# A change to a kernel

A Trainium2 kernel in raw Bass. Each change is traced through the code before it is run; then its result is given, and at the end why.

## The inputs

From the reference program:

~~~python
D_MODEL = 1024
BATCH = 1
SEQ = 256
DEPTH = 1
D_PLE = 256
D_MIX = D_MODEL
S5_WIDTH = D_MIX // 2
S5_GROUP = 16
S5_GROUPS = S5_WIDTH // S5_GROUP
S5_STATE = 64
RWKV_WIDTH = D_MIX - S5_WIDTH
RWKV_HEAD = 64
RWKV_HEADS = RWKV_WIDTH // RWKV_HEAD
D_IN = S5_WIDTH + 3 * RWKV_WIDTH
DECAY_LORA = 64
ICLR_LORA = 64
GATE_LORA = 128
RWKV_GN_EPS = 64e-5
N_EXPERTS = 32
TOP_K = 4
D_FF = D_MODEL
SWIGLU_LIMIT = 7.0
SWIGLU_ALPHA = 1.702
MOE_BLOCK = 256
RMS_EPS = 1e-6
LAMBDA_RE_MAX = -1e-4
kernel_name = 'hybrid_s5_rwkv7_moe_ple_layer'
~~~

The reference program's inputs, by name, type and shape:

~~~text
x: float32 [1, 256, 1024]
p: float32 [1, 1, 256, 256]
norm_mix_g: float32 [1, 1024]
w_in: float32 [1, 1024, 2048]
s5_lam_re: float32 [1, 32, 64]
s5_lam_im: float32 [1, 32, 64]
s5_log_dt: float32 [1, 32]
s5_b_re: float32 [1, 32, 64, 16]
s5_b_im: float32 [1, 32, 64, 16]
s5_c_re: float32 [1, 32, 16, 64]
s5_c_im: float32 [1, 32, 16, 64]
s5_d: float32 [1, 512]
s5_w_glu: float32 [1, 512, 512]
rwkv_mu_rkv: float32 [1, 3, 512]
rwkv_mu_wag: float32 [1, 3, 1024]
rwkv_w0: float32 [1, 512]
rwkv_w1: float32 [1, 1024, 64]
rwkv_w2: float32 [1, 64, 512]
rwkv_a0: float32 [1, 512]
rwkv_a1: float32 [1, 1024, 64]
rwkv_a2: float32 [1, 64, 512]
rwkv_g1: float32 [1, 1024, 128]
rwkv_g2: float32 [1, 128, 512]
rwkv_k_k: float32 [1, 512]
rwkv_k_a: float32 [1, 512]
rwkv_r_k: float32 [1, 8, 64]
rwkv_ln_w: float32 [1, 512]
rwkv_ln_b: float32 [1, 512]
w_out: float32 [1, 1024, 1024]
norm_moe_g: float32 [1, 1024]
router_w: float32 [1, 1024, 32]
router_b: float32 [1, 32]
exp_w_gate: float32 [1, 32, 1024, 1024]
exp_b_gate: float32 [1, 32, 1024]
exp_w_up: float32 [1, 32, 1024, 1024]
exp_b_up: float32 [1, 32, 1024]
exp_w_down: float32 [1, 32, 1024, 1024]
exp_b_down: float32 [1, 32, 1024]
norm_ple_g: float32 [1, 1024]
ple_w_proj: float32 [1, 256, 1024]
ple_w_gate: float32 [1, 1024, 1024]
final_norm_g: float32 [1024]
~~~

## The kernel

This version passes the check below. Parts that the changes do not touch are left out, as marked.

~~~python
from contextlib import ExitStack
import numpy as np
import concourse.bass as bass
from concourse import mybir
P = 128
T = 256
D = 1024
KD = D // P
W = 512
FT = W // P
TT = T // P
CH = 64
# ... lines 13 to 15 left out
E = 32
TOPK = 4
SLOTS = 64
MAX_PASS = T // SLOTS
GROUP = 4
RUN = 4
NC = 3 * KD // RUN
QUAD = 4
RING = (0, 4, 8, 12, 16, 20, 33, 43)
NSLOT = len(RING)
SLOT = RUN * 1024
UNIT = 1024
ARENA = 47
# ... lines 29 to 32 left out
I32 = mybir.dt.int32
# ... lines 34 to 42 left out
C_ID, C_ONES, C_TRI, C_HEAD, C_IOTA = 0, 128, 256, 384, 512
# ... lines 44 to 48 left out
C_PICK = C_E32 + E
NCONST = C_PICK + E
PARAMS = {}
# ... lines 52 to 56 left out
NPARAM = sum(c for _, c in PARAMS.values())
# ... lines 58 to 77 left out
def layer(nc, io):
    with ExitStack() as ctx:
        def sb(name, shape, dt=F32):
            return ctx.enter_context(nc.sbuf_tensor(name, shape, dt))
        def sem(name):
            return ctx.enter_context(nc.semaphore(name))
        arena = sb("arena", [P, ARENA * UNIT])
        con = sb("con", [P, NCONST])
        par = sb("par", [P, NPARAM + 2])
# ... lines 87 to 96 left out
        banks = [ctx.enter_context(nc.psum_tensor(f"bank{i}", [P, 512], F32)) for i in range(8)]
        def un(i, n=1):
            return arena[:, i * UNIT:(i + n) * UNIT]
# ... lines 100 to 103 left out
        def prm(name):
            a, n = PARAMS[name]
            return par[:, a:a + n]
        ident = con[:, C_ID:C_ID + P]
# ... lines 108 to 110 left out
        xw, xa, xg = feat(37, 2), feat(39, 2), feat(41, 2)
# ... lines 112 to 129 left out
        root, ones_early = un(24)[:, 0:T], un(24)[:, 512:512 + P]
# ... lines 131 to 136 left out
        at, bh, kh, rt = feat(31), feat(42), feat(5), feat(37)
# ... lines 138 to 144 left out
        x_tok, x2 = (un(a, 2).rearrange("p (t d) -> p t d", d=D) for a in (26, 31))
        wout = [un(8 + 2 * c, 2).rearrange("p (k n) -> p k n", n=D) for c in range(4)]
        ring = [un(a, RUN).rearrange("p (k n) -> p k n", n=D) for a in RING]
# ... lines 148 to 150 left out
        sg, xc = cc.rearrange("p m n -> p (m n)"), rec[:, 0:D // 2]
        router = un(41)[:, 0:KD * E].rearrange("p (k e) -> p k e", k=KD)
        x2T = [feat(25 + 3 * (k // 4))[:, k % 4, :] for k in range(KD)]
        logits = [banks[6][:, 0:E], banks[7][:, 0:E]]
        ssq, inv = small[:, 0:TT], small[:, TT:2 * TT]
        rbias = bb[:, 0, 0:E]
# ... lines 157 to 159 left out
        extra = [un(a) for a in (24, 25, 26, 29)]
        bias_rest, bias_parts = (un(34), un(46)), un(39).bitcast(BF16).rearrange("p (m d) -> p m d", m=2)
        bias_down = un(42)[:, 0:D // 2]
        def by_run(row):
            return row.rearrange("p (c k m) -> p c m k", k=GROUP, m=P)
        def plain(row):
            return row.rearrange("p (c m k) -> p c m k", k=GROUP, m=P)
# ... lines 167 to 184 left out
        p_in = sem("p_in")
        bias_in = sem("bias_in")
        extra_in = sem("extra_in")
        chunk_in = [sem(f"chunk_in{c}") for c in range(NSLOT)]
        def chain(eng, name):
            n = [0]
            def link(ins):
                n[0] += 1
                ins.then_inc(s[name], 1)
                eng.wait_ge(s[name], n[0])
            return link
        def mm(out, lhsT, rhs, start, stop):
            return nc.tensor.matmul(out, lhsT, rhs, start=start, stop=stop, skip_group_check=True)
# ... lines 198 to 203 left out
        SCORE_BANK = (4, 6, 0, 4, 6)
# ... lines 205 to 210 left out
        def ple_proj(n, bank):
            t, hf = n // 2, n % 2
# ... lines 213 to 218 left out
        def chunk_src(c, e):
            w = expert_weights[c // (KD // RUN)]
            k = RUN * (c % (KD // RUN))
            g = k // GROUP * GROUP
            rows = w[bass.ds(e, 1), g * P:(g + GROUP) * P, :].rearrange("o (p k) n -> p o k n", k=GROUP)
# ... lines 224 to 230 stand in the diff
                sp.dma_start(par[:, 0:NPARAM], io["params"]).then_inc(s["params_in"], 16)
                for hf in range(2):
                    sp.dma_start(xT[:, 4 * hf:4 * hf + 4, :], io["xT"].rearrange("(k p) t -> p k t", p=P)[:, 4 * hf:4 * hf + 4, :]).then_inc(xT_in[hf], 16)
                w = io["w_in"].rearrange("(k p) n -> p k n", p=P)
                for n, q in enumerate(order):
                    sp.dma_start(win[q][:, :, :], w[:, :, q * T:(q + 1) * T]).then_inc(win_in[q], 16)
                    if n == 1:
                        sp.dma_start(lora1[:, :, :], io["lora1"].rearrange("(k p) n -> p k n", p=P)).then_inc(s["lora_in"], 16)
                        sp.dma_start(lora2[:, :], io["lora2"]).then_inc(s["lora_in"], 16)
                        sp.dma_start(con[:, :], io["consts"]).then_inc(s["consts_in"], 16)
                sp.dma_start(wglu[:, :, :], io["w_glu"].rearrange("(k p) n -> p k n", p=P)).then_inc(s["glu_in"], 16)
# ... lines 242 to 253 left out
                for r in range(4):
                    hf = r % 2
# ... lines 256 to 266 left out
                sp.dma_start(wproj[:, :, :], io["ple_w_proj"].rearrange("(k p) n -> p k n", p=P)).then_inc(p_in, 16)
                sp.dma_start(x_tok[:, :, :], io["x"].rearrange("(t p) d -> p t d", p=P)).then_inc(s["x_in"], 16)
# ... lines 269 to 271 left out
                sp.dma_start(slot(1), chunk_src(1, 0)).then_inc(chunk_in[1], 16)
                sp.wait_ge(s["mix_rw_ready"], 2)
                for c in (6, 7):
                    sp.dma_start(slot(c), chunk_src(c % NC, 1)).then_inc(chunk_in[c], 16)
                sp.wait_ge(s["out_done"], 4)
                for c in (2, 3):
# ... lines 278 to 287 stand in the diff
                pool.dma_start(bb[:, 0, :], io["s5_b_re"]).then_inc(s["s5_in"], 16)
                pool.dma_start(bb[:, 1, :], io["s5_b_im"]).then_inc(s["s5_in"], 16)
                pool.dma_start(cc[:, 0, :], io["s5_c_re"]).then_inc(s["s5_in"], 16)
                pool.dma_start(cc[:, 1, :], io["s5_c_im"]).then_inc(s["s5_in"], 16)
                pool.wait_ge(s["proj_done"], at_place[0])
                nc.gpsimd.memset(EL, 1.0).then_inc(s["pool_set"], 1)
                pool.wait_ge(s["pool_set"], 1)
                nc.gpsimd.memset(EL[:, :, 0::CH], 0.0).then_inc(s["pool_set"], 1)
                pool.wait_ge(s["proj_done"], at_place[1])
                nc.gpsimd.memset(un(2, 2), 0.0).then_inc(s["pool_set"], 1)
            @block.scalar
            def _(act):
# ... lines 300 to 340 left out
                def lora_out(m):
                    dst, bias = ((lw, "w0"), (la, "a0"), (lg, None))[m]
# ... lines 343 to 458 left out
                for t in range(TT):
# ... lines 460 to 464 left out
                    A(yrs[:, :, o], banks[7].rearrange("p (f t) -> p f t", t=P), ACT.Sqrt,
                      bias=par[:, NPARAM + 1:NPARAM + 2], scale=1.0 / CH).then_inc(s["var_root"], 1)
                def x2_norm(t):
                    act.wait_ge(s["x2_ready"], 2 * t + 2)
                    link(A(spare_row, x2[:, t, :], ACT.Square, accum_out=ssq[:, t:t + 1]))
                    A(inv[:, t:t + 1], ssq[:, t:t + 1], ACT.Sqrt, bias=par[:, NPARAM:NPARAM + 1], scale=1.0 / D).then_inc(s["x2_root"], 1)
                def x2_turned(t, half):
                    act.wait_ge(s["x2_turned"], 2 * t + half + 1)
                    for k in range(4 * half, 4 * half + 4):
                        last = A(x2T[k][:, t * P:(t + 1) * P], banks[4 + half][:, (k % 4) * P:(k % 4 + 1) * P], ACT.Copy, scale=prm("g_moe")[:, k:k + 1])
                    last.then_inc(s["x2T_ready"], 1)
                x2_norm(0)
                x2_turned(0, 0)
                x2_turned(0, 1)
# ... lines 479 to 485 stand in the diff
                V = nc.vector
                tt, ts, stt = V.tensor_tensor, V.tensor_scalar, V.scalar_tensor_tensor
                def reduce_angle(dst, turns, arg):
                    link(ts(turns, arg, INV_2PI, ROUND, ALU.mult, ALU.add))
# ... lines 490 to 494 left out
                V.memset(par[:, NPARAM + 1:NPARAM + 2], 64e-5).then_inc(s["eps_ready"], 1)
# ... lines 496 to 779 left out
                def residual(n):
                    o = slice((n % 2) * 512, (n % 2 + 1) * 512)
                    dve.wait_ge(s["out_done"], n + 1)
                    tt(x2[:, n // 2, o], x_tok[:, n // 2, o], banks[OUT_BANK[n]][:, :], ALU.add).then_inc(s["x2_ready"], 1)
                residual(0)
                residual(1)
                residual(2)
                residual(3)
# ... lines 788 to 794 stand in the diff
                for _ in range(20):
                    mm(banks[0][:, 0:P], ones_early, ones_early, True, True)
                for k in range(KD):
                    pe.wait_ge(s["sq_ready"], k // 4 + 1)
                    last = mm(banks[7][:, 0:T], ones_early, sq[:, k, :], k == 0, k == KD - 1)
                last.then_inc(s["rms_summed"], 1)
                def project(n):
                    q = order[n]
                    pe.wait_ge(win_in[q], 32 if q in (2, 3, 6, 7) else 16)
                    if n >= 2:
                        pe.wait_ge(s["h_ready"], 1)
# ... lines 806 to 858 left out
                def s5_out(g):
# ... lines 860 to 865 left out
                    bank = banks[2 + g % 2]
# ... lines 867 to 1084 left out
                pe.wait_ge(s["x2_ready"], 4)
                turn_x2(1, 1).then_inc(s["x2_turned"], 1)
                pe.wait_ge(p_in, 48)
                ple_proj(2, banks[2]).then_inc(s["ple_done"], 1)
                for k in range(KD):
# ... lines 1090 to 1098 stand in the diff
        return arena[:, i * UNIT:(i + n) * UNIT]
    def prm(name):
        a, n = PARAMS[name]
        return par[:, a:a + n]
    ident = con[:, C_ID:C_ID + P]
    ones = con[:, C_ONES:C_ONES + P]
    tri = con[:, C_TRI:C_TRI + P]
    HF = D // 2
    y = un(40)[:, 0:HF]
    xg = un(40)[:, HF:2 * HF].rearrange("p (k s) -> p k s", k=KD)
    gt = un(41)[:, 0:HF]
    up = un(41)[:, HF:2 * HF]
    actT = un(42)[:, HF:2 * HF].rearrange("p (h k s) -> p k h s", h=2, k=4)
    gT = un(37)[:, 0:TT * P].rearrange("p (t m) -> p t m", t=TT)
    pg = un(37)[:, 256:512].rearrange("p (t m) -> p t m", t=TT)
    onehot = un(37)[:, 512:640].rearrange("p (t m) -> p t m", t=TT)
    pick = un(37)[:, 640:672].bitcast(BF16)
    lg = un(38)[:, 0:64].rearrange("p (t e) -> p t e", t=TT)
    gates = un(38)[:, 64:128].rearrange("p (t e) -> p t e", t=TT)
    mask = un(38)[:, 128:192].rearrange("p (t e) -> p t e", t=TT)
    rank = un(38)[:, 192:256].rearrange("p (t e) -> p t e", t=TT)
    top = un(38)[:, 256:272].rearrange("p (t e) -> p t e", t=TT)
    topi = un(38)[:, 272:288].bitcast(U32).rearrange("p (t e) -> p t e", t=TT)
    topf = un(38)[:, 288:304].rearrange("p (t e) -> p t e", t=TT)
    ex = un(38)[:, 304:320].rearrange("p (t e) -> p t e", t=TT)
    st = un(37)[:, 800:832]
    hot = un(38)[:, 512:512 + TT * TOPK * E].rearrange("p (t j e) -> p t j e", t=TT, j=TOPK)
    hotg = un(38)[:, 768:768 + TT * TOPK * E].rearrange("p (t j e) -> p t j e", t=TT, j=TOPK)
# ... lines 1127 to 1138 stand in the diff
        "y_ready", "scattered", "picked")}
    def mm(out, lhsT, rhs, start, stop):
        return nc.tensor.matmul(out, lhsT, rhs, start=start, stop=stop, skip_group_check=True)
    links = {}
    def chain(eng, name):
        n = links.setdefault(name, [0])
        def link(ins):
            n[0] += 1
            ins.then_inc(s[name], 1)
            eng.wait_ge(s[name], n[0])
        return link
    ple = [un(28 - n // 2)[:, (n % 2) * HF:(n % 2 + 1) * HF] for n in range(4)]
    PLE_ORDER = (2, 3, 0, 1)
    iota = con[:, C_IOTA:C_IOTA + P]
    GATE, UP, GAT, YB = banks[4], banks[5], banks[6], banks[7]
# ... lines 1154 to 1157 left out
    def route_scalar(act):
        copy_ple(act, 0)
        act.wait_ge(s["top_ready"], 1)
        for t in range(TT):
            last = nc.scalar.activation(ex[:, t, 0:4], top[:, t, 0:4], ACT.Exp, bias=st[:, 2 + t:3 + t], accum_out=st[:, 4 + t:5 + t])
        last.then_inc(s["exp_ready"], 1)
        copy_ple(act, 1)
        copy_ple(act, 2)
        move_gathered(act, 0)
        act.wait_ge(s["gates_turned"], 1)
        nc.scalar.activation(gatesT, banks[5][:, 0:P], ACT.Copy).then_inc(s["gatesT_ready"], 1)
    def one_hot(e):
        for t in range(TT):
            nc.vector.tensor_scalar(onehot[:, t, :], iota[:, 0:SLOTS], rank[:, t, bass.ds(e, 1)], inv[:, t:t + 1], ALU.is_equal, ALU.mult).then_inc(s["hot_ready"], 1)
    def gathered_times_gain():
        nc.vector.tensor_tensor(xg[:, :, :].rearrange("p (h k) s -> p k h s", h=2), GAT[:, :].rearrange("p (k h s) -> p k h s", h=2, k=4),
                                prm("g_moe_run").rearrange("p (h k) -> p k h", h=2)[:, :, :, None].to_broadcast([P, 4, 2, SLOTS]), ALU.mult).then_inc(s["xg_ready"], 1)
    def gather():
        for t in range(TT):
            for hf in range(2):
                last = mm(GAT[hf * 64:hf * 64 + 64, :], onehot[:, t, :], x2[:, t, hf * HF:(hf + 1) * HF], t == 0, t == TT - 1)
        last.then_inc(s["gathered"], 1)
    def move_gathered(act, n):
        act.wait_ge(s["gathered"], n + 1)
        nc.scalar.activation(by_run(xc), plain(GAT[:, :]), ACT.Copy).then_inc(s["moved"], 1)
    def turn_gathered(pe, n):
        pe.wait_ge(s["moved"], n + 1)
        for k in range(4):
            last = nc.tensor.transpose(GAT[:, k * P:(k + 1) * P], xc[:, k * P:(k + 1) * P], ident)
        last.then_inc(s["spread"], 1)
    def clear_expert_state(dve):
        V = nc.vector
# ... lines 1190 to 1193 left out
    def route_vector(dve):
        link = chain(dve, "dve")
        V = nc.vector
        tt, ts, stt = V.tensor_tensor, V.tensor_scalar, V.scalar_tensor_tensor
# ... lines 1198 to 1219 left out
        dve.wait_ge(s["exp_ready"], 1)
        link(V.reciprocal(st[:, 6:8], st[:, 4:6]))
        for t in range(TT):
            m = ts(ex[:, t, 0:TOPK], ex[:, t, 0:TOPK], st[:, 6 + t:7 + t], None, ALU.mult)
        link(m)
        link(tt(hotg[:, :, :, :], hot[:, :, :, :], ex[:, :, 0:TOPK][:, :, :, None].to_broadcast(every), ALU.mult))
        V.tensor_reduce(gates[:, :, :], hotg.rearrange("p t j e -> p t e j"), AX.X, ALU.add).then_inc(s["gates_ready"], 1)
        link(V.tensor_reduce(cnt[:, 0:1], banks[4][:, TT * E:TT * E + E], AX.X, ALU.max))
# ... lines 1228 to 1235 stand in the diff
    def route_tensor(pe):
        pe.wait_ge(mixer["x2_ready"], 4)
        ple_proj(3, banks[3]).then_inc(mixer["ple_done"], 1)
        ple_proj(0, banks[0]).then_inc(mixer["ple_done"], 1)
        pe.wait_ge(s["mask_ready"], 1)
        mm(banks[4][:, 0:32], tri, mask[:, 0, :], True, True)
        mm(banks[4][:, 32:64], ones, mask[:, 0, :], True, False)
        mm(banks[4][:, 32:64], tri, mask[:, 1, :], False, True)
        mm(banks[4][:, 64:96], ones, mask[:, 0, :], True, False)
# ... lines 1245 to 1258 stand in the diff
    def scatter():
        for t in range(TT):
            for hf in range(2):
# ... lines 1262 to 1505 stand in the diff
    return np.asarray(v).reshape(KD // GROUP, P, GROUP).transpose(0, 2, 1)
def lay_out(a):
    f = {k: np.asarray(v) for k, v in a.items()}
    o = {}
# ... lines 1510 to 1516 left out
    cols = dict(g_mix=f["norm_mix_g"], mu_w=mw[0], mu_a=mw[1], mu_g=mw[2], mu_r=mr[0], mu_k=mr[1], mu_v=mr[2],
                w0=f["rwkv_w0"], a0=f["rwkv_a0"], k_k=f["rwkv_k_k"], k_a=f["rwkv_k_a"], r_k=f["rwkv_r_k"],
                ln_w=f["rwkv_ln_w"], ln_b=f["rwkv_ln_b"], s5_d=f["s5_d"], g_moe=f["norm_moe_g"],
                g_ple=f["norm_ple_g"], g_moe_run=in_runs(f["norm_moe_g"]), lam_re=f["s5_lam_re"], lam_im=f["s5_lam_im"], log_dt=dt)
# ... lines 1521 to 1535 left out
def kernel(**inputs):
# ... lines 1537 to 1539 left out
    arrays, io = {}, {}
    for name, a in lay_out(inputs).items():
        a = np.ascontiguousarray(a)
        arrays["in_" + name] = a
        io[name] = nc.dram_tensor("in_" + name, a.shape, mybir.dt.from_np(a.dtype), kind="ExternalInput").ap()
    io["out"] = nc.dram_tensor("out_0", (T, D), F32, kind="ExternalOutput").ap()
# ... lines 1546 to 1548 left out
~~~

## The check

Each version is built for the chip and then run in the instruction-level simulator with its race detector on. The run must end, and the outputs must be finite and agree with the reference within bounds. A version can fail by a data race, a semaphore race, a deadlock, NaN or inf, wrong values, a read of memory that it has not written, or a refusal by the build. The simulator fills memory that was never written with NaN and refuses most reads of bytes that still belong to an earlier tile.

## Change 1, to the kernel above

~~~diff
--- before.py
+++ after.py
@@ -224,7 +224,8 @@
             return rows[:, :, k - g:k - g + RUN, :].rearrange("p o k n -> p (o k n)")
         def slot(c):
             return un(RING[c], RUN)
-        clear_expert_state, route_scalar, route_vector, route_tensor, rest = experts(nc, io, ctx, arena, con, par, banks, ring, slot, extra, sg, xc, chunk_in, extra_in, chunk_src, p_in, ple_proj, s, logits, inv, by_run, plain, x2, bias_parts, bias_down, rbias)
+        ahead = chunk_src(NSLOT % NC, 1)
+        clear_expert_state, rest_sync, rest_scalar, rest_vector, rest_tensor = experts(nc, io, ctx, arena, con, par, banks, ring, slot, ahead, extra, sg, xc, chunk_in, extra_in, chunk_src, p_in, ple_proj, s, logits, inv, by_run, plain, x2, bias_parts, bias_down, rbias)
         with nc.Block() as block:
             @block.sync
             def _(sp):
@@ -278,10 +279,8 @@
                     sp.dma_start(slot(c), chunk_src(c, 0)).then_inc(chunk_in[c], 16)
                 sp.wait_ge(s["logits_done"], 1)
                 sp.wait_ge(s["x2_root"], 2)
-                sp.wait_ge(s["ple_done"], 4)
-                ahead = chunk_src(NSLOT % NC, 1)
                 sp.dma_start(un(24, 3), ahead[:, 0:3 * D]).then_inc(extra_in, 16)
-                sp.dma_start(un(29), ahead[:, 3 * D:4 * D]).then_inc(extra_in, 16)
+                rest_sync(sp)
             @block.gpsimd
             def _(pool):
                 pool.wait_ge(win_in[order[0]], 16)
@@ -479,7 +478,7 @@
                 x2_turned(1, 0)
                 x2_turned(1, 1)
                 x2_norm(1)
-                route_scalar(act)
+                rest_scalar(act)
             @block.vector
             def _(dve):
                 link = chain(dve, "dve_chain")
@@ -788,7 +787,7 @@
                 for t in range(TT):
                     dve.wait_ge(s["x2_root"], t + 1)
                     link(V.reciprocal(inv[:, t:t + 1], inv[:, t:t + 1]))
-                route_vector(dve)
+                rest_vector(dve)
             @block.tensor
             def _(pe):
                 pe.wait_ge(s["eps_ready"], 1)
@@ -1090,9 +1089,8 @@
                     pe.wait_ge(s["x2T_ready"], 3 + k // 4)
                     last = mm(logits[1], x2T[k][:, P:T], router[:, k, :], k == 0, k == KD - 1)
                 last.then_inc(s["logits_done"], 1)
-                route_tensor(pe)
-        rest()
-def experts(nc, io, ctx, arena, con, par, banks, ring, slot, extra, sg, xc, chunk_in, extra_in, chunk_src, p_in, ple_proj, mixer, logits, inv, by_run, plain, x2, bias_parts, bias_down, rbias):
+                rest_tensor(pe)
+def experts(nc, io, ctx, arena, con, par, banks, ring, slot, ahead, extra, sg, xc, chunk_in, extra_in, chunk_src, p_in, ple_proj, mixer, logits, inv, by_run, plain, x2, bias_parts, bias_down, rbias):
     def sb(name, shape, dt=F32):
         return ctx.enter_context(nc.sbuf_tensor(name, shape, dt))
     def un(i, n=1):
@@ -1127,12 +1125,12 @@
     gatesT = un(37)[:, 672:672 + P]
     cnt = un(38)[:, 384:416]
     cflag = un(38)[:, 416:424]
-    nquad = un(38)[:, 424:425].bitcast(I32)
     nbase = un(38)[:, 425:426].bitcast(I32)
+    nlast = un(38)[:, 426:427].bitcast(I32)
     def sem(name):
         return ctx.enter_context(nc.semaphore(name))
     s = {n: sem("m_" + n) for n in (
-        "moved", "spread", "gates_ready", "gates_turned", "gatesT_ready", "ple_copied", "top_ready", "exp_ready",
+        "moved", "spread", "counted", "gates_ready", "gates_turned", "gatesT_ready", "ple_copied", "top_ready", "exp_ready",
         "mask_ready", "rank_done", "dve", "swish_ready",
         "ranks_moved", "hot_ready", "gathered", "xg_ready", "gate_done", "up_done", "chunks_used",
         "gt_ready", "sig_ready", "act_ready", "pg_ready", "gT_done", "gT_ready", "actT_done", "actT_ready",
@@ -1228,8 +1226,9 @@
         link(tt(cflag[:, 1:MAX_PASS], cnt[:, 0:1].to_broadcast([P, MAX_PASS - 1]),
                 con[:, C_TIME + SLOTS:C_TIME + T:SLOTS], ALU.is_gt))
         link(V.tensor_reduce(cnt[:, 1:2], cflag[:, 1:MAX_PASS], AX.X, ALU.add))
-        ts(nquad[:, 0:1], cnt[:, 1:2], float(E // QUAD), float(E // QUAD), ALU.mult, ALU.add)
-        ts(nbase[:, 0:1], cnt[:, 1:2], float(E * NC), float((E - QUAD) * NC), ALU.mult, ALU.add)
+        link(ts(nbase[:, 0:1], cnt[:, 1:2], float(E * NC), float((E - 2 * QUAD) * NC), ALU.mult, ALU.add))
+        link(ts(nlast[:, 0:1], cnt[:, 1:2], float(E // QUAD), float(E // QUAD - 1), ALU.mult, ALU.add))
+        V.memset(cnt[:, 2:3], 0.0).then_inc(s["counted"], 1)
         dve.wait_ge(s["spread"], 1)
         gathered_times_gain()
     rows = [slice(n * E, (n + 1) * E) for n in range(4)]
@@ -1245,14 +1244,13 @@
         mm(banks[4][:, 64:96], ones, mask[:, 1, :], False, True).then_inc(s["rank_done"], 1)
         pe.wait_ge(s["hot_ready"], 2)
         gather()
-        turn_gathered(pe, 0)
         pe.wait_ge(s["gates_ready"], 1)
         for n in range(4):
             last = mm(banks[5][rows[n], 0:P], gates[:, n // 2, :], ident, True, True)
         last.then_inc(s["gates_turned"], 1)
+        turn_gathered(pe, 0)
+    def open_outputs(pe):
         ple_proj(1, banks[1]).then_inc(mixer["ple_done"], 1)
-    def open_outputs(pe):
-        pe.wait_ge(s["gatesT_ready"], 1)
         pe.wait_ge(s["ple_copied"], 4)
         for n in range(4):
             mm(banks[n][:, :], gatesT[rows[n], :], bias_down[rows[n], :], True, False)
@@ -1262,244 +1260,284 @@
                 a = slice(hf * 64, hf * 64 + 64)
                 last = mm(banks[2 * t + hf][:, :], gT[a, t, :], y[a, :], False, True)
         return last
-    def count(eng):
-        return eng.value_load(nquad[0:1, 0:1], min_val=E // QUAD, max_val=MAX_PASS * E // QUAD)
+    def count_last(eng):
+        return eng.value_load(nlast[0:1, 0:1], min_val=E // QUAD - 1, max_val=MAX_PASS * E // QUAD - 1)
     fin = un(33, 2).rearrange("p (t d) -> p t d", d=D)
     t2 = {n: sem("t_" + n) for n in (
         "fg_in", "scattered", "x3_ready", "squared", "root", "inverse", "turned", "h_ready",
         "gate_done", "sig_ready", "x4_ready", "squared2", "root2", "out_ready", "out")}
     fg = un(4)
-    def rest():
-        with nc.Block() as block:
-            @block.sync
-            def _(sp):
-                n_quad = count(sp)
-                base = sp.value_load(nbase[0:1, 0:1], min_val=(E - QUAD) * NC, max_val=(MAX_PASS * E - QUAD) * NC)
-                for i in range(NSLOT + 1, QUAD * NC):
-                    sp.wait_ge(s["chunks_used"], i - NSLOT if i <= 2 * NSLOT else i - NSLOT + 1)
-                    sp.dma_start(slot((i - 1) % NSLOT), chunk_src(i % NC, i // NC)).then_inc(chunk_in[(i - 1) % NSLOT], 16)
-                with sp.Fori(1, n_quad) as q:
-                    for i in range(QUAD * NC):
-                        if i % NC == 0:
-                            e = sp.snap((QUAD * q + i // NC) % E)
-                        sp.wait_ge(s["chunks_used"], QUAD * NC * q + (i - NSLOT + 1))
-                        sp.dma_start(slot((i - 1) % NSLOT), chunk_src(i % NC, e)).then_inc(chunk_in[(i - 1) % NSLOT], 16)
-                wg = io["ple_w_gate"].rearrange("(c k p) n -> c p k n", p=P, k=RUN)
-                for i in range(2):
-                    sp.wait_ge(s["chunks_used"], base + (QUAD * NC + i - NSLOT + 1))
-                    sp.dma_start(ring[(i - 1) % NSLOT][:, :, :], wg[i]).then_inc(chunk_in[(i - 1) % NSLOT], 16)
-                sp.wait_ge(s["chunks_used"], base + (QUAD * NC - 5))
-                sp.dma_start(fg[:, :], io["final_g"].to_broadcast([P, D])).then_inc(t2["fg_in"], 16)
-            @block.scalar
-            def _(act):
-                n_quad = count(act)
+    def expert_sync(sp):
+        for i in range(NSLOT + 1, QUAD * NC):
+            sp.wait_ge(s["chunks_used"], i - NSLOT if i <= 2 * NSLOT else i - NSLOT + 1)
+            sp.dma_start(slot((i - 1) % NSLOT), chunk_src(i % NC, i // NC)).then_inc(chunk_in[(i - 1) % NSLOT], 16)
+            if i == NSLOT + 4:
+                sp.wait_ge(mixer["ple_done"], 4)
+                sp.dma_start(extra[3], ahead[:, 3 * D:4 * D]).then_inc(extra_in, 16)
+        sp.wait_ge(s["counted"], 1)
+        base = sp.value_load(nbase[0:1, 0:1], min_val=(E - 2 * QUAD) * NC, max_val=(MAX_PASS * E - 2 * QUAD) * NC)
+        n_last = count_last(sp)
+        with sp.Fori(1, n_last) as q:
+            for i in range(QUAD * NC):
+                if i % NC == 0:
+                    e = sp.snap((QUAD * q + i // NC) % E)
+                sp.wait_ge(s["chunks_used"], QUAD * NC * q + (i - NSLOT + 1))
+                sp.dma_start(slot((i - 1) % NSLOT), chunk_src(i % NC, e)).then_inc(chunk_in[(i - 1) % NSLOT], 16)
+        for i in range(QUAD * NC - 1):
+            sp.wait_ge(s["chunks_used"], base + (QUAD * NC + i - NSLOT + 1))
+            sp.dma_start(slot((i - 1) % NSLOT), chunk_src(i % NC, E - QUAD + i // NC)).then_inc(chunk_in[(i - 1) % NSLOT], 16)
+        end, last = (QUAD * NC - 2) % NSLOT, chunk_src(NC - 1, E - 1)
+        sp.wait_ge(s["chunks_used"], base + (2 * QUAD * NC - NSLOT))
+        sp.dma_start(slot(end)[:, 0:2 * D], last[:, 0:2 * D]).then_inc(chunk_in[end], 16)
+        sp.dma_start(slot(end)[:, 2 * D:4 * D], last[:, 2 * D:4 * D]).then_inc(extra_in, 16)
+        wg = io["ple_w_gate"].rearrange("(c k p) n -> c p k n", p=P, k=RUN)
+        for i in range(2):
+            sp.wait_ge(s["chunks_used"], base + (2 * QUAD * NC + i - NSLOT + 1))
+            sp.dma_start(ring[(i - 1) % NSLOT][:, :, :], wg[i]).then_inc(chunk_in[(i - 1) % NSLOT], 16)
+        sp.wait_ge(s["chunks_used"], base + (2 * QUAD * NC - 5))
+        sp.dma_start(fg[:, :], io["final_g"].to_broadcast([P, D])).then_inc(t2["fg_in"], 16)
+    def expert_scalar(act):
+        def expert(n, first=False, last=False):
+            act.wait_ge(s["gt_ready"], n + 1)
+            nc.scalar.activation(sg, gt, ACT.Sigmoid, scale=1.702).then_inc(s["sig_ready"], 1)
+            if first:
                 copy_ple(act, 3)
-                def expert(n):
-                    act.wait_ge(s["gt_ready"], n + 1)
-                    nc.scalar.activation(sg, gt, ACT.Sigmoid, scale=1.702).then_inc(s["sig_ready"], 1)
-                    act.wait_ge(s["gT_done"], n + 2)
-                    act.wait_ge(s["scattered"], n + 1)
-                    nc.scalar.activation(gT[:, :, :], YB[:, 0:TT * P].rearrange("p (t m) -> p t m", t=TT), ACT.Copy).then_inc(s["gT_ready"], 1)
-                    act.wait_ge(s["actT_done"], n + 1)
-                    nc.scalar.activation(actT[:, :, :, :], GATE[:, :].rearrange("p (k h s) -> p k h s", h=2, k=4), ACT.Copy).then_inc(s["actT_ready"], 1)
-                    move_gathered(act, n + 1)
-                with act.Fori(0, n_quad) as q:
-                    for place in range(QUAD):
-                        expert(QUAD * q + place)
-            @block.vector
-            def _(dve):
-                V = nc.vector
-                tt, ts, stt = V.tensor_tensor, V.tensor_scalar, V.scalar_tensor_tensor
-                n_quad = count(dve)
-                def expert(n):
-                    e = dve.snap(n % E)
-                    e_next = dve.snap((n + 1) % E)
-                    dve.wait_ge(s["gT_done"], n + 1)
-                    for t in range(TT):
-                        ts(pg[:, t, :], iota, rank[:, t, bass.ds(e, 1)], gates[:, t, bass.ds(e, 1)], ALU.is_equal, ALU.mult).then_inc(s["pg_ready"], 1)
-                    V.tensor_copy(pick, con[:, bass.ds(e + C_PICK, 1)].to_broadcast([P, SLOTS])).then_inc(s["picked"], 1)
-                    dve.wait_ge(s["pg_ready"], 2 * n + 2)
-                    for t in range(TT):
-                        ts(rank[:, t, bass.ds(e, 1)], rank[:, t, bass.ds(e, 1)], -float(SLOTS), None, ALU.add).then_inc(s["ranks_moved"], 1)
-                    dve.wait_ge(s["ranks_moved"], 2 * n + 2)
-                    one_hot(e_next)
-                    dve.wait_ge(s["gate_done"], n + 1)
-                    ts(gt, GATE[:, :], 7.0, None, ALU.min).then_inc(s["gt_ready"], 1)
-                    dve.wait_ge(s["gt_ready"], n + 1)
-                    dve.wait_ge(s["sig_ready"], n + 1)
-                    tt(sg, sg, gt, ALU.mult).then_inc(s["swish_ready"], 1)
-                    dve.wait_ge(s["up_done"], n + 1)
-                    ts(up, UP[:, :], 7.0, -7.0, ALU.min, ALU.max).then_inc(s["swish_ready"], 1)
-                    dve.wait_ge(s["swish_ready"], 2 * n + 2)
-                    stt(by_run(gt), plain(up), 1.0, plain(sg), ALU.add, ALU.mult).then_inc(s["act_ready"], 1)
-                    dve.wait_ge(s["spread"], n + 2)
-                    gathered_times_gain()
-                    dve.wait_ge(s["chunks_used"], NC * n + NC)
-                    dve.wait_ge(s["scattered"], n + 1)
-                    V.tensor_copy(y, YB[:, :]).then_inc(s["y_ready"], 1)
-                with dve.Fori(0, n_quad) as q:
-                    for place in range(QUAD):
-                        expert(QUAD * q + place)
-            @block.tensor
-            def _(pe):
-                n_quad = count(pe)
-                def weights(q, j):
-                    if q is None and j == NSLOT:
-                        pe.wait_ge(extra_in, 32)
-                        return extra
-                    c = j if q is None and j < NSLOT else (j - 1) % NSLOT
-                    if q is None:
-                        pe.wait_ge(chunk_in[c], 16 if j < NSLOT else 16 * ((j - 1) // NSLOT + 1))
-                    else:
-                        pe.wait_ge(chunk_in[c], 16 * QUAD * NC // NSLOT * q + 16 * ((j - 1) // NSLOT + 1))
-                    return [ring[c][:, k, :] for k in range(RUN)]
-                def expert(q, n, place):
-                    pe.wait_ge(s["xg_ready"], n + 1)
-                    pe.wait_ge(s["actT_ready"], n + 1)
-                    for m, (bank, done) in enumerate(((GATE, "gate_done"), (UP, "up_done"))):
-                        for k in range(KD):
-                            if k % RUN == 0:
-                                w = weights(q, place + (KD * m + k) // RUN)
-                            for hf in range(2):
-                                last = mm(bank[hf * 64:hf * 64 + 64, :], xg[:, k, :], w[k % RUN][:, hf * HF:(hf + 1) * HF], k == 0, False)
-                            if k % RUN == RUN - 1:
-                                last.then_inc(s["chunks_used"], 1)
-                        pe.wait_ge(s["picked"], n + 1)
-                        for hf in range(2):
-                            last = mm(bank[hf * 64:hf * 64 + 64, :], pick, bias_parts[:, m, hf * HF:(hf + 1) * HF], False, True)
-                        last.then_inc(s[done], 1)
-                    if q is None and place == 0:
-                        open_outputs(pe)
-                    pe.wait_ge(s["gT_ready"], n + 1)
-                    pe.wait_ge(s["y_ready"], n + 1)
-                    scatter().then_inc(s["scattered"], 1)
-                    pe.wait_ge(s["pg_ready"], 2 * n + 2)
-                    for t in range(TT):
-                        last = nc.tensor.transpose(YB[:, t * P:(t + 1) * P], pg[:, t, :], ident)
-                    last.then_inc(s["gT_done"], 1)
-                    pe.wait_ge(s["act_ready"], n + 1)
-                    for k in range(4):
-                        last = nc.tensor.transpose(GATE[:, k * P:(k + 1) * P], gt[:, k * P:(k + 1) * P], ident)
-                    last.then_inc(s["actT_done"], 1)
-                    pe.wait_ge(s["hot_ready"], 2 * n + 4)
-                    gather()
-                    pe.wait_ge(s["actT_ready"], n + 2)
-                    pe.wait_ge(s["gT_ready"], n + 2)
-                    for k in range(KD):
-                        if k == RUN:
-                            turn_gathered(pe, n + 1)
-                        if k % RUN == 0:
-                            w = weights(q, place + (2 * KD + k) // RUN)
-                        for hf in range(2):
-                            last = mm(YB[hf * 64:hf * 64 + 64, :], actT[:, k % 4, k // 4, :], w[k % RUN][:, hf * HF:(hf + 1) * HF], k == 0, k == KD - 1)
-                        if k % RUN == RUN - 1:
-                            last.then_inc(s["chunks_used"], 1)
-                for place in range(QUAD):
-                    expert(None, place, NC * place)
-                with pe.Fori(1, n_quad) as q:
-                    for place in range(QUAD):
-                        expert(q, QUAD * q + place, NC * place)
-        hT2 = un(24, 2).rearrange("p (t k c) -> p t k c", t=TT, k=KD)
-        sig = un(35, 2).rearrange("p (t d) -> p t d", d=D)
-        scr, scr2 = (un(a, 2).rearrange("p (t d) -> p t d", d=D) for a in (41, 31))
-        st2 = un(38)[:, 0:32]
-        sums, roots, inv = st2[:, 0:2], st2[:, 4:6], st2[:, 6:8]
-        sums2, roots2, inv2 = st2[:, 8:12], st2[:, 12:14], st2[:, 14:16]
-        with nc.Block() as block:
-            @block.vector
-            def _(dve):
-                link = chain(dve, "dve")
-                def finish(t):
-                    dve.wait_ge(t2["root2"], t + 1)
-                    V.reciprocal(inv2[:, t:t + 1], roots2[:, t:t + 1]).then_inc(t2["inverse"], 1)
-                    dve.wait_ge(t2["inverse"], t + 2)
-                    dve.wait_ge(t2["fg_in"], 16)
+            act.wait_ge(s["gT_done"], n + 2)
+            act.wait_ge(s["scattered"], n + 1)
+            nc.scalar.activation(gT[:, :, :], YB[:, 0:TT * P].rearrange("p (t m) -> p t m", t=TT), ACT.Copy).then_inc(s["gT_ready"], 1)
+            act.wait_ge(s["actT_done"], n + 1)
+            nc.scalar.activation(actT[:, :, :, :], GATE[:, :].rearrange("p (k h s) -> p k h s", h=2, k=4), ACT.Copy).then_inc(s["actT_ready"], 1)
+            if not last:
+                move_gathered(act, n + 1)
+        for place in range(QUAD):
+            expert(place, first=place == 0)
+        act.wait_ge(s["counted"], 1)
+        n_last = count_last(act)
+        with act.Fori(1, n_last) as q:
+            for place in range(QUAD):
+                expert(QUAD * q + place)
+        for place in range(QUAD):
+            expert(QUAD * n_last + place, last=place == QUAD - 1)
+    def expert_vector(dve):
+        V = nc.vector
+        tt, ts, stt = V.tensor_tensor, V.tensor_scalar, V.scalar_tensor_tensor
+        dve.wait_ge(s["counted"], 1)
+        n_last = count_last(dve)
+        def expert(n, last=False):
+            e = dve.snap(n % E)
+            e_next = dve.snap((n + 1) % E)
+            dve.wait_ge(s["gT_done"], n + 1)
+            for t in range(TT):
+                ts(pg[:, t, :], iota, rank[:, t, bass.ds(e, 1)], gates[:, t, bass.ds(e, 1)], ALU.is_equal, ALU.mult).then_inc(s["pg_ready"], 1)
+            V.tensor_copy(pick, con[:, bass.ds(e + C_PICK, 1)].to_broadcast([P, SLOTS])).then_inc(s["picked"], 1)
+            dve.wait_ge(s["pg_ready"], 2 * n + 2)
+            for t in range(TT):
+                ts(rank[:, t, bass.ds(e, 1)], rank[:, t, bass.ds(e, 1)], -float(SLOTS), None, ALU.add).then_inc(s["ranks_moved"], 1)
+            dve.wait_ge(s["ranks_moved"], 2 * n + 2)
+            if not last:
+                one_hot(e_next)
+            dve.wait_ge(s["gate_done"], n + 1)
+            ts(gt, GATE[:, :], 7.0, None, ALU.min).then_inc(s["gt_ready"], 1)
+            dve.wait_ge(s["gt_ready"], n + 1)
+            dve.wait_ge(s["sig_ready"], n + 1)
+            tt(sg, sg, gt, ALU.mult).then_inc(s["swish_ready"], 1)
+            dve.wait_ge(s["up_done"], n + 1)
+            ts(up, UP[:, :], 7.0, -7.0, ALU.min, ALU.max).then_inc(s["swish_ready"], 1)
+            dve.wait_ge(s["swish_ready"], 2 * n + 2)
+            stt(by_run(gt), plain(up), 1.0, plain(sg), ALU.add, ALU.mult).then_inc(s["act_ready"], 1)
+            if not last:
+                dve.wait_ge(s["spread"], n + 2)
+                gathered_times_gain()
+            dve.wait_ge(s["chunks_used"], NC * n + NC)
+            dve.wait_ge(s["scattered"], n + 1)
+            V.tensor_copy(y, YB[:, :]).then_inc(s["y_ready"], 1)
+        with dve.Fori(0, n_last) as q:
+            for place in range(QUAD):
+                expert(QUAD * q + place)
+        q = n_last
+        for place in range(QUAD):
+            expert(QUAD * q + place, place == QUAD - 1)
+    def expert_tensor(pe):
+        def weights(q, j):
+            if q is None and j == NSLOT:
+                pe.wait_ge(extra_in, 32)
+                return extra
+            c = j if q is None and j < NSLOT else (j - 1) % NSLOT
+            if q is None:
+                pe.wait_ge(chunk_in[c], 16 if j < NSLOT else 16 * ((j - 1) // NSLOT + 1))
+            else:
+                pe.wait_ge(chunk_in[c], 16 * QUAD * NC // NSLOT * q + 16 * ((j - 1) // NSLOT + 1))
+            return [ring[c][:, k, :] for k in range(RUN)]
+        def expert(q, n, place, last=False):
+            pe.wait_ge(s["xg_ready"], n + 1)
+            pe.wait_ge(s["actT_ready"], n + 1)
+            for m, (bank, done) in enumerate(((GATE, "gate_done"), (UP, "up_done"))):
+                for k in range(KD):
+                    if k % RUN == 0:
+                        w = weights(q, place + (KD * m + k) // RUN)
                     for hf in range(2):
-                        o = slice(hf * HF, (hf + 1) * HF)
-                        stt(fin[:, t, o], fin[:, t, o], inv2[:, t:t + 1], fg[:, o], ALU.mult, ALU.mult).then_inc(t2["out_ready"], 1)
-                V = nc.vector
-                tt, ts, stt = V.tensor_tensor, V.tensor_scalar, V.scalar_tensor_tensor
-                for t in range(TT):
-                    for hf in range(2):
-                        dve.wait_ge(t2["scattered"], 2 * t + hf + 1)
-                        o = slice(hf * HF, (hf + 1) * HF)
-                        tt(fin[:, t, o], x2[:, t, o], banks[2 * t + hf][:, :], ALU.add).then_inc(t2["x3_ready"], 1)
-                for n in range(4):
-                    t, kh = n // 2, n % 2
-                    dve.wait_ge(t2["turned"], n + 1)
-                    tt(hT2[:, t, 4 * kh:4 * kh + 4, :], banks[n].rearrange("p (k c) -> p k c", c=P),
-                       prm("g_ple")[:, 4 * kh:4 * kh + 4][:, :, None].to_broadcast([P, 4, P]), ALU.mult).then_inc(t2["h_ready"], 1)
-                dve.wait_ge(t2["root"], 1)
-                V.reciprocal(inv, roots).then_inc(t2["inverse"], 1)
-                for n in range(4):
-                    t, hf = n // 2, n % 2
-                    o = slice(hf * HF, (hf + 1) * HF)
-                    dve.wait_ge(t2["sig_ready"], n + 1)
-                    link(tt(sig[:, t, o], sig[:, t, o], ple[n], ALU.mult))
-                    tt(fin[:, t, o], fin[:, t, o], sig[:, t, o], ALU.add).then_inc(t2["x4_ready"], 1)
-                    if n == 2:
-                        finish(0)
-                finish(1)
-            @block.scalar
-            def _(act):
-                A = nc.scalar.activation
-                eps = par[:, NPARAM:NPARAM + 1]
-                for t in range(TT):
-                    act.wait_ge(t2["x3_ready"], 2 * t + 2)
-                    A(scr[:, t, :], fin[:, t, :], ACT.Square, accum_out=sums[:, t:t + 1]).then_inc(t2["squared"], 1)
-                act.wait_ge(t2["squared"], 2)
-                A(roots, sums, ACT.Sqrt, bias=eps, scale=1.0 / D).then_inc(t2["root"], 1)
-                for n in range(4):
-                    t, hf = n // 2, n % 2
-                    o = slice(hf * HF, (hf + 1) * HF)
-                    act.wait_ge(t2["gate_done"], n + 1)
-                    act.wait_ge(t2["inverse"], 1)
-                    A(sig[:, t, o], banks[n][:, :], ACT.Sigmoid, scale=inv[:, t:t + 1]).then_inc(t2["sig_ready"], 1)
-                    if hf:
-                        A(st2[:, 16 + t:17 + t], par[:, NPARAM:NPARAM + 1], ACT.Sqrt)
-                        for m in (n - 1, n):
-                            act.wait_ge(t2["x4_ready"], m + 1)
-                            A(scr2[:, t, (m % 2) * HF:(m % 2 + 1) * HF], fin[:, t, (m % 2) * HF:(m % 2 + 1) * HF], ACT.Square, accum_out=sums2[:, m:m + 1]).then_inc(t2["squared2"], 1)
-                        act.wait_ge(t2["squared2"], 3 * t + 2)
-                        A(sums2[:, 2 * t:2 * t + 1], sums2[:, 2 * t:2 * t + 1], ACT.Identity, bias=sums2[:, 2 * t + 1:2 * t + 2]).then_inc(t2["squared2"], 1)
-                        act.wait_ge(t2["squared2"], 3 * t + 3)
-                        A(roots2[:, t:t + 1], sums2[:, 2 * t:2 * t + 1], ACT.Sqrt, bias=eps, scale=1.0 / D).then_inc(t2["root2"], 1)
-            @block.tensor
-            def _(pe):
-                for t in range(TT):
-                    for hf in range(2):
-                        a = slice(hf * 64, hf * 64 + 64)
-                        mm(banks[2 * t + hf][:, :], gT[a, t, :], y[a, :], False, True).then_inc(t2["scattered"], 1)
-                n_quad = count(pe)
-                def gate(n, chunks):
-                    t, hf = n // 2, n % 2
-                    for c in chunks:
-                        pe.wait_ge(chunk_in[(c - 1) % NSLOT], 16 * QUAD * NC // NSLOT * n_quad + 16 * c)
-                        for k in range(RUN * c, RUN * c + RUN):
-                            last = mm(banks[n][:, :], hT2[:, t, k, :], ring[(c - 1) % NSLOT][:, k % RUN, hf * HF:(hf + 1) * HF], k == 0, k == KD - 1)
-                    return last
-                for _ in range(8):
-                    mm(banks[7][:, 0:P], ident, ident, True, True)
-                for n in range(4):
-                    t, kh = n // 2, n % 2
-                    pe.wait_ge(t2["x3_ready"], 2 * t + 2)
-                    for k in range(4 * kh, 4 * kh + 4):
-                        last = nc.tensor.transpose(banks[n][:, (k % 4) * P:(k % 4 + 1) * P], fin[:, t, k * P:(k + 1) * P], ident)
-                    last.then_inc(t2["turned"], 1)
-                for n in range(4):
-                    pe.wait_ge(t2["h_ready"], 4 if n > 1 else 2)
-                    gate(n, (0,))
-                for n in range(4):
-                    gate(n, (1,)).then_inc(t2["gate_done"], 1)
-            @block.sync
-            def _(sp):
-                o = io["out"].rearrange("(t p) d -> p t d", p=P)
-                for n in range(4):
-                    t, hf = n // 2, n % 2
-                    sp.wait_ge(t2["out_ready"], n + 1)
-                    sp.dma_start(o[:, t, hf * HF:(hf + 1) * HF], fin[:, t, hf * HF:(hf + 1) * HF]).then_inc(t2["out"], 16)
-                sp.wait_ge(t2["out"], 16 * 4)
-    return clear_expert_state, route_scalar, route_vector, route_tensor, rest
+                        ins = mm(bank[hf * 64:hf * 64 + 64, :], xg[:, k, :], w[k % RUN][:, hf * HF:(hf + 1) * HF], k == 0, False)
+                    if k % RUN == RUN - 1:
+                        ins.then_inc(s["chunks_used"], 1)
+                pe.wait_ge(s["picked"], n + 1)
+                if q is None:
+                    pe.wait_ge(mixer["bias_split"], 2)
+                    pe.wait_ge(s["gatesT_ready"], 1)
+                for hf in range(2):
+                    ins = mm(bank[hf * 64:hf * 64 + 64, :], pick, bias_parts[:, m, hf * HF:(hf + 1) * HF], False, True)
+                ins.then_inc(s[done], 1)
+            if q is None and place == 0:
+                open_outputs(pe)
+            pe.wait_ge(s["gT_ready"], n + 1)
+            pe.wait_ge(s["y_ready"], n + 1)
+            scatter().then_inc(s["scattered"], 1)
+            pe.wait_ge(s["pg_ready"], 2 * n + 2)
+            for t in range(TT):
+                ins = nc.tensor.transpose(YB[:, t * P:(t + 1) * P], pg[:, t, :], ident)
+            ins.then_inc(s["gT_done"], 1)
+            pe.wait_ge(s["act_ready"], n + 1)
+            for k in range(4):
+                ins = nc.tensor.transpose(GATE[:, k * P:(k + 1) * P], gt[:, k * P:(k + 1) * P], ident)
+            ins.then_inc(s["actT_done"], 1)
+            if not last:
+                pe.wait_ge(s["hot_ready"], 2 * n + 4)
+                gather()
+            pe.wait_ge(s["actT_ready"], n + 2)
+            pe.wait_ge(s["gT_ready"], n + 2)
+            for k in range(KD):
+                if k == RUN and not last:
+                    turn_gathered(pe, n + 1)
+                if k % RUN == 0:
+                    w = weights(q, place + (2 * KD + k) // RUN)
+                if last and k == KD - RUN // 2:
+                    pe.wait_ge(extra_in, 48)
+                for hf in range(2):
+                    ins = mm(YB[hf * 64:hf * 64 + 64, :], actT[:, k % 4, k // 4, :], w[k % RUN][:, hf * HF:(hf + 1) * HF], k == 0, k == KD - 1)
+                if k % RUN == RUN - 1:
+                    ins.then_inc(s["chunks_used"], 1)
+        for place in range(QUAD):
+            expert(None, place, NC * place)
+        pe.wait_ge(s["counted"], 1)
+        n_last = count_last(pe)
+        with pe.Fori(1, n_last) as q:
+            for place in range(QUAD):
+                expert(q, QUAD * q + place, NC * place)
+        q = n_last
+        for place in range(QUAD):
+            expert(q, QUAD * q + place, NC * place, place == QUAD - 1)
+    hT2 = un(24, 2).rearrange("p (t k c) -> p t k c", t=TT, k=KD)
+    sig = un(35, 2).rearrange("p (t d) -> p t d", d=D)
+    scr, scr2 = (un(a, 2).rearrange("p (t d) -> p t d", d=D) for a in (41, 31))
+    st2 = un(38)[:, 0:32]
+    sums, roots, inv_ple = st2[:, 0:2], st2[:, 4:6], st2[:, 6:8]
+    sums2, roots2, inv2 = st2[:, 8:12], st2[:, 12:14], st2[:, 14:16]
+    def tail_vector(dve):
+        link = chain(dve, "dve")
+        def finish(t):
+            dve.wait_ge(t2["root2"], t + 1)
+            V.reciprocal(inv2[:, t:t + 1], roots2[:, t:t + 1]).then_inc(t2["inverse"], 1)
+            dve.wait_ge(t2["inverse"], t + 2)
+            dve.wait_ge(t2["fg_in"], 16)
+            for hf in range(2):
+                o = slice(hf * HF, (hf + 1) * HF)
+                stt(fin[:, t, o], fin[:, t, o], inv2[:, t:t + 1], fg[:, o], ALU.mult, ALU.mult).then_inc(t2["out_ready"], 1)
+        V = nc.vector
+        tt, ts, stt = V.tensor_tensor, V.tensor_scalar, V.scalar_tensor_tensor
+        for t in range(TT):
+            for hf in range(2):
+                dve.wait_ge(t2["scattered"], 2 * t + hf + 1)
+                o = slice(hf * HF, (hf + 1) * HF)
+                tt(fin[:, t, o], x2[:, t, o], banks[2 * t + hf][:, :], ALU.add).then_inc(t2["x3_ready"], 1)
+        for n in range(4):
+            t, kh = n // 2, n % 2
+            dve.wait_ge(t2["turned"], n + 1)
+            tt(hT2[:, t, 4 * kh:4 * kh + 4, :], banks[n].rearrange("p (k c) -> p k c", c=P),
+               prm("g_ple")[:, 4 * kh:4 * kh + 4][:, :, None].to_broadcast([P, 4, P]), ALU.mult).then_inc(t2["h_ready"], 1)
+        dve.wait_ge(t2["root"], 1)
+        V.reciprocal(inv_ple, roots).then_inc(t2["inverse"], 1)
+        for n in range(4):
+            t, hf = n // 2, n % 2
+            o = slice(hf * HF, (hf + 1) * HF)
+            dve.wait_ge(t2["sig_ready"], n + 1)
+            link(tt(sig[:, t, o], sig[:, t, o], ple[n], ALU.mult))
+            tt(fin[:, t, o], fin[:, t, o], sig[:, t, o], ALU.add).then_inc(t2["x4_ready"], 1)
+            if n == 2:
+                finish(0)
+        finish(1)
+    def tail_scalar(act):
+        A = nc.scalar.activation
+        eps = par[:, NPARAM:NPARAM + 1]
+        for t in range(TT):
+            act.wait_ge(t2["x3_ready"], 2 * t + 2)
+            A(scr[:, t, :], fin[:, t, :], ACT.Square, accum_out=sums[:, t:t + 1]).then_inc(t2["squared"], 1)
+        act.wait_ge(t2["squared"], 2)
+        A(roots, sums, ACT.Sqrt, bias=eps, scale=1.0 / D).then_inc(t2["root"], 1)
+        for n in range(4):
+            t, hf = n // 2, n % 2
+            o = slice(hf * HF, (hf + 1) * HF)
+            act.wait_ge(t2["gate_done"], n + 1)
+            act.wait_ge(t2["inverse"], 1)
+            A(sig[:, t, o], banks[n][:, :], ACT.Sigmoid, scale=inv_ple[:, t:t + 1]).then_inc(t2["sig_ready"], 1)
+            if hf:
+                A(st2[:, 16 + t:17 + t], par[:, NPARAM:NPARAM + 1], ACT.Sqrt)
+                for m in (n - 1, n):
+                    act.wait_ge(t2["x4_ready"], m + 1)
+                    A(scr2[:, t, (m % 2) * HF:(m % 2 + 1) * HF], fin[:, t, (m % 2) * HF:(m % 2 + 1) * HF], ACT.Square, accum_out=sums2[:, m:m + 1]).then_inc(t2["squared2"], 1)
+                act.wait_ge(t2["squared2"], 3 * t + 2)
+                A(sums2[:, 2 * t:2 * t + 1], sums2[:, 2 * t:2 * t + 1], ACT.Identity, bias=sums2[:, 2 * t + 1:2 * t + 2]).then_inc(t2["squared2"], 1)
+                act.wait_ge(t2["squared2"], 3 * t + 3)
+                A(roots2[:, t:t + 1], sums2[:, 2 * t:2 * t + 1], ACT.Sqrt, bias=eps, scale=1.0 / D).then_inc(t2["root2"], 1)
+    def tail_tensor(pe):
+        n_last = count_last(pe)
+        pe.wait_ge(s["y_ready"], QUAD * n_last + QUAD + 1)
+        pe.wait_ge(s["gT_ready"], QUAD * n_last + QUAD + 1)
+        for t in range(TT):
+            for hf in range(2):
+                a = slice(hf * 64, hf * 64 + 64)
+                mm(banks[2 * t + hf][:, :], gT[a, t, :], y[a, :], False, True).then_inc(t2["scattered"], 1)
+        def gate(n, chunks):
+            t, hf = n // 2, n % 2
+            for c in chunks:
+                pe.wait_ge(chunk_in[(c - 1) % NSLOT], 16 * QUAD * NC // NSLOT * n_last + 16 * (QUAD * NC // NSLOT + c))
+                for k in range(RUN * c, RUN * c + RUN):
+                    last = mm(banks[n][:, :], hT2[:, t, k, :], ring[(c - 1) % NSLOT][:, k % RUN, hf * HF:(hf + 1) * HF], k == 0, k == KD - 1)
+            return last
+        for _ in range(8):
+            mm(banks[7][:, 0:P], ident, ident, True, True)
+        for n in range(4):
+            t, kh = n // 2, n % 2
+            pe.wait_ge(t2["x3_ready"], 2 * t + 2)
+            for k in range(4 * kh, 4 * kh + 4):
+                last = nc.tensor.transpose(banks[n][:, (k % 4) * P:(k % 4 + 1) * P], fin[:, t, k * P:(k + 1) * P], ident)
+            last.then_inc(t2["turned"], 1)
+        for n in range(4):
+            pe.wait_ge(t2["h_ready"], 4 if n > 1 else 2)
+            gate(n, (0,))
+        for n in range(4):
+            gate(n, (1,)).then_inc(t2["gate_done"], 1)
+    def tail_sync(sp):
+        o = io["out"].rearrange("(t p) d -> p t d", p=P)
+        for n in range(4):
+            t, hf = n // 2, n % 2
+            sp.wait_ge(t2["out_ready"], n + 1)
+            sp.dma_start(o[:, t, hf * HF:(hf + 1) * HF], fin[:, t, hf * HF:(hf + 1) * HF]).then_inc(t2["out"], 16)
+        sp.wait_ge(t2["out"], 16 * 4)
+    def sync(sp):
+        expert_sync(sp)
+        tail_sync(sp)
+    def scalar(act):
+        route_scalar(act)
+        expert_scalar(act)
+        tail_scalar(act)
+    def vector(dve):
+        route_vector(dve)
+        expert_vector(dve)
+        tail_vector(dve)
+    def tensor(pe):
+        route_tensor(pe)
+        expert_tensor(pe)
+        tail_tensor(pe)
+    return clear_expert_state, sync, scalar, vector, tensor
 def columns(v):
     return np.ascontiguousarray(np.asarray(v).reshape(-1, P).T)
 def in_runs(v):
~~~

### Trace

1. Hunks in order.
- `layer`: `ahead` is built earlier and passed on; the returned names change.
- Sync: the DMA into units 24 to 26 loses its `ple_done` 4 wait. Unit 29 moves into `expert_sync`, and `rest_sync(sp)` runs in the mixer block.
- Scalar, vector, tensor: the `rest_*` functions run in the same block, and the two later blocks with their boundaries go.
- `experts`: `nquad` (column 424 of unit 38) goes, `nlast` (426) comes, and semaphore `counted` is added.
- `route_vector`: `nbase` and `nlast` are linked, then a memset increments `counted`.
- `route_tensor`: `turn_gathered` moves after `gates_turned`; `ple_proj(1)` and the `gatesT_ready` wait move.
- Expert loops: the first quad, a loop 1..n_last-1 and a last quad are split apart. The final expert skips `one_hot`, gather and turn, and its last chunk is split in two.
- Tail: waits on `y_ready` and `gT_ready` are added, chunk counts shift, and `inv` becomes `inv_ple`.

2. Are the counts right? E//QUAD = 8 and NC = 6, so a quad is 24 chunks. With no extra pass, `nlast` = 0*8+7 = 7 and `nbase` = 24*6 = 144. Quads are 0..7, 192 chunks, and the last quad starts at 168 = base+24. With three extra passes `nlast` = 31 and `nbase` = 720; 768 chunks, last quad at 744. Both fit the `value_load` bounds (7..31, 144..720).

3. Are those words written before they are read? `link(ts(nbase...))` and `link(ts(nlast...))` wait for completion, and only then does the memset of `cnt[:, 2:3]` increment `counted`. Sync, scalar, vector and tensor each wait for `counted` 1 before their first load. The second tensor load in the tail reads column 426. `st2` takes columns 0..31, `hot` begins at 512 and `cflag` ends at 424, so nothing printed overwrites it.

4. Ring, first quad. i=9 waits for 1 used chunk and fills slot 0; i=12 waits for 4 and fills slot 3; i=16 waits for 8 and fills slot 7. i=17 waits for 10 and fills slot 0, whose occupant was chunk 9. After i=12 comes `ple_done` 4 and then `extra[3]`. Could that be a cycle? The tensor engine reaches 4 used chunks in expert 0, finishes the bias matmuls and calls `open_outputs`, whose first act is `ple_proj(1)` with the fourth `ple_done`. Chunk 8 is first needed in expert 1 (`extra_in` 32). No turn of this waits on what the sync queue issues behind that wait, so there is no cycle.

5. Expert 0 start-up. `open_outputs` waits for `ple_copied` 4. Scalar does `copy_ple(act, 3)` after `gt_ready` 1 and the sigmoid; vector gives `gt_ready` after `gate_done` 1, already issued before `open_outputs`. `gate_done` needs `picked` 1, `bias_split` 2 and `gatesT_ready` 1. Scalar's gatesT copy needs `gates_turned`, which the tensor engine now gives before waiting for `moved` 1. Scalar moves the gathered rows before waiting for `gates_turned`, and those need `gathered` 1 from `gather()`, earlier still. Everything is reachable.

6. PSUM without the block boundary. Bank 4: `tensor_reduce(cnt[:, 0:1], banks[4]...)` is linked, and `xg_ready` 1 comes later on the same engine. GATE matmuls wait for `xg_ready` 1. Bank 5: scalar reads it into gatesT, and UP would overwrite it. The wait for `gatesT_ready` sits after the gate loop of m=0 and before UP's first matmul, so it holds. Banks 0..3: bias matmuls follow `ple_copied` 4.

7. Units 24, 25, 26 are filled after `logits_done` 1 and `x2_root` 2. Unit 25 is x2T k=0..3, read by the logits. Unit 26 is x_tok, whose reads precede `x2_ready` 4, which `x2_root` 2 implies. Does `ple_proj` read these units? Its operand positions are in omitted lines. Only unit 29 keeps a `ple_done` 4 wait, which is consistent with the operands not being in 24..26, but the printed lines do not settle it.

8. Bias data. `bias_parts` is read by the tensor engine behind the new `bias_split` 2. `bias_down` is read in `open_outputs`; its DMA and wait are omitted. Whether `bias_split` 2 implies that landing cannot be read here. The semaphore's name and count are also in omitted lines. This is the weakest point.

9. Middle trip, q=1: j=0 uses slot 7 at 48. Slot 7 had chunk 7 (16), chunk 16 (32) and chunk 24 (48), so it agrees. Sync for q=1, i=0 waits for 17 used; chunk 16, index counting from 0, is then used.

10. Last quad on sync: i=0 waits base+17 and i=22 waits base+39. The final chunk (i=23) waits base+40 and uses slot 22%8 = 6, whose previous occupant is relative chunk 39, so base+40 is the right count. Columns 0:2D raise `chunk_in[6]`; columns 2D:4D raise `extra_in` to 48. On tensor, j=23 waits slot 6 at 48q+48: one load as chunk 6, then 15 and 22 relative to the later layout. Chunk 6 (16), 15 (32), 23 (48) is the correct list for quad 0, because (j-1)%8 = 6 gives 7, 15, 23 and only chunk 6 stands in for 7. k=6 waits for `extra_in` 48, and k 6 and 7 are the second half. The earlier wait for 32 lies long before this third increment, ordered by `chunks_used`.

11. Final expert. `one_hot`, `gather`, `move_gathered`, `turn_gathered` and `gathered_times_gain` are all skipped together, and `hot_ready` and `spread` have no orphan wait. Scalar still waits `gT_done` n+2 and `actT_done` n+1, both given. The tail waits for `y_ready` 4*n_last+5: 32 experts plus the initial 1 equals 33. `gT_ready` likewise.

12. Tail loads. wg 0 goes to slot 7 at base+41 (relative chunk 40 last), wg 1 to slot 0 at base+42, and `fg` at unit 4 is slot 1 at base+43 (chunk 42). Slot 7 has 2+3n_last loads before wg, so wg makes 3(n_last+1), matching 48n_last+48. Slot 0 has 3(n_last+1), plus one, matching +16.

13. Tail memory. `fin` and `sig` are units 33..36, slot 6. Vector writes `fin` after `t2["scattered"]`, on tensor matmuls behind every expert matmul; the Trainium skill's TensorE page says matmuls complete in program order. `scr` (41, 42) follows `x3_ready`, hence the same point, and gt, up, actT and bias_down are finished. The bank 7 warm-up follows `y_ready` and `gT_ready`, so both YB readers are done. `scr2` over x2 follows `x4_ready`.

14. Names. `one_hot` closes over the parameter `inv`, and the tail's array is now `inv_ple`, so no clobbering binding arises. Inside `expert_tensor`, `last` is a flag and matmuls use `ins`. `chain(dve, "dve")` shares its count through `links`. Vector now has sixteen snaps instead of eight; whether registers suffice is not shown.

15. Weighing. No printed line leads to a failure. The riskiest new access is the UP matmul over bank 5, closed by `pe.wait_ge(s["gatesT_ready"], 1)`. What remains is a possible data race on `bias_down` or the ple operands behind omitted lines, then a build refusal over registers. A pass is the forecast.

Verdict before the run: it passes the check (chance of passing: 75 in 100).

### Result

The version passed the check.

## Why change 1 passed

A near version failed with a data race:

~~~text
PsumBankConflict: PSUM bank conflict (core 0): DVE READ(bank7) and the earlier PE WRITE(bank7) both use PSUM bank 7, partitions 0-31, and nothing orders them: the earlier instruction is PE instruction #3725 and engine DVE is only synchronized with PE instructions through #3715.
Prior Instruction I-4875 :  PE Matmult out=[dt.float32@bank7_set:[[512, 128], [1, 128]]] in=[dt.float32@con_set:[[1536, 128], [1, 128]], dt.float32@con_set:[[1536, 128], [1, 128]]] start_tensor_calc=True stop_tensor_calc=True tile_size=(128, 128) tile_position=(0, 0) 
[cut]
~~~

From that version to this one:

~~~diff
--- before.py
+++ after.py
@@ -1489,9 +1489,11 @@
                 A(roots2[:, t:t + 1], sums2[:, 2 * t:2 * t + 1], ACT.Sqrt, bias=eps, scale=1.0 / D).then_inc(t2["root2"], 1)
     def tail_tensor(pe):
+        n_last = count_last(pe)
+        pe.wait_ge(s["y_ready"], QUAD * n_last + QUAD + 1)
+        pe.wait_ge(s["gT_ready"], QUAD * n_last + QUAD + 1)
         for t in range(TT):
             for hf in range(2):
                 a = slice(hf * 64, hf * 64 + 64)
                 mm(banks[2 * t + hf][:, :], gT[a, t, :], y[a, :], False, True).then_inc(t2["scattered"], 1)
-        n_last = count_last(pe)
         def gate(n, chunks):
             t, hf = n // 2, n % 2
~~~

The most fragile place is the tensor engine's passage from the last expert to the tail. The last expert ends with matmuls into `YB`, which is `banks[7]`, and vector then reads them in `V.tensor_copy(y, YB[:, :])`. Before the change a `nc.Block()` boundary stood between that copy and the tail. Now `tail_tensor(pe)` follows on the same engine: it reads `y` and then issues `mm(banks[7][:, 0:P], ident, ident, True, True)`.

`pe.wait_ge(s["y_ready"], QUAD * n_last + QUAD + 1)` restores the order. With `n_last` = 7 it asks for 33, one start value and 32 experts, so the last copy is complete.

The near version lacked that wait. Its message gives a DVE READ of bank 7 and an earlier PE Matmult whose two inputs are both `con` with 128 columns, which matches the warm-up. The DVE instruction is not printed; it is likely the last `tensor_copy`. The `gT_ready` wait added beside it asks for a value the last expert already awaited (n+2 with n = `4*n_last+3`), so `y_ready` does the work.

The deciding rule comes from the message: nothing orders two engines on one bank. The Trainium skill's PSUM page agrees that such overlap raises a collision on the chip. The same wait also orders the tail's reads of `y`; the printed part of the message does not report that race.

The trace in hindsight. The forecast was right. Step 13 decided it, with the count 33 from step 11: "The bank 7 warm-up follows `y_ready` and `gT_ready`". Step 15 ranked the bank 5 access as riskier, but the near run broke at bank 7.

Step 10 is false where it says "chunk 6, 15 and 22": chunk 22 goes to slot (22-1)%8 = 5, and slot 6 gets 6, 15 and 23, as the step's later list has it. The other counts recompute. Step 1 is too broad where it gives a split first quad and a loop 1..n_last-1: vector keeps its first quad inside `dve.Fori(0, n_last)` and only its last quad is split off.

Steps 7, 8 and 14 left doubts on omitted lines: the ple operands, the landing of `bias_down` and the registers. The pass settles these for the build and the simulator only. The start value of `y_ready` in step 11 also rests on an omitted line.

To carry over. When a block boundary is removed between two phases, list each bank and buffer that the next phase writes or reads first, and find a semaphore wait covering the last access by another engine, here vector's final copy out of `YB`.
